# A change to a kernel

A Trainium2 kernel in Tile for eight cores. Each change is traced through the code before it is run; then its result is given, and at the end why.

## The inputs

From the reference program:

~~~python
D_MODEL = 1024
BATCH = 1
SEQ = 1024
DEPTH = 1
GRID_W = 64
HG_HEADS = 4
HG_DK = 128
HG_DV = 128
HG_W = HG_HEADS * HG_DK
HG_CHUNK = 64
AT_HEADS = 8
AT_KV_HEADS = 2
AT_GROUP = AT_HEADS // AT_KV_HEADS
AT_HD = 64
AT_W = AT_HEADS * AT_HD
AT_KV_W = AT_KV_HEADS * AT_HD
Q_BLOCK = 128
ROPE_THETA = 10000.0
ROPE_AXIS_DIM = AT_HD // 2
D_FF = 2816
CONV_W = 3
EPS = 1e-6
IN_SIZES = (HG_W, HG_W, HG_W, HG_W, HG_W,
            AT_W, AT_KV_W, AT_KV_W,
            D_MODEL, D_MODEL)
D_IN = int(sum(IN_SIZES))
IN_SPLITS = tuple(int(v) for v in np.cumsum(IN_SIZES)[:-1])
kernel_name = "hybrid_hgrn2_gqa2drope_convffn_encoder"
_first_inputs = setup_float32
_narrow_inputs = setup_float32
~~~

The reference program's inputs, by name, type and shape, before any split over the cores:

~~~text
x: bfloat16 [1, 1024, 1024]
norm1_g: bfloat16 [1, 1024]
w_in: bfloat16 [1, 1024, 5376]
hg_lb_fwd: bfloat16 [2, 512]
hg_lb_bwd: bfloat16 [2, 512]
hg_onorm_g: bfloat16 [1, 128]
q_norm_g: bfloat16 [1, 64]
k_norm_g: bfloat16 [1, 64]
w_branch_a: bfloat16 [1, 512, 1024]
w_branch_b: bfloat16 [1, 512, 1024]
w_out: bfloat16 [1, 1024, 1024]
norm2_g: bfloat16 [1, 1024]
w_up: bfloat16 [1, 1024, 5632]
conv_w: bfloat16 [1, 3, 5632]
conv_b: bfloat16 [1, 5632]
w_down: bfloat16 [1, 2816, 1024]
~~~

## The kernel

This version passes the check below.

~~~python
from contextlib import ExitStack
import ml_dtypes
import numpy as np
import concourse.bass as bass
from concourse import mybir
BF = mybir.dt.bfloat16
FH = mybir.dt.float16
F32 = mybir.dt.float32
U8 = mybir.dt.uint8
AF = mybir.ActivationFunctionType
OP = mybir.AluOpType
AX = mybir.AxisListType
EPS = 1e-6
GROUPS = [list(range(8))]
def input_shard_spec():
    return {}
def _tables():
    bf = ml_dtypes.bfloat16
    eye = np.eye(128, dtype=np.float32)
    perm = np.stack([eye, eye[::-1]]).astype(bf)
    pos = np.arange(1024)
    inv = 10000.0 ** (-np.arange(0, 32, 2, dtype=np.float32) / 32.0)
    trig = []
    for d in range(2):
        t = pos if d == 0 else 1023 - pos
        cols = []
        for p in (t // 64, t % 64):
            ang = p.astype(np.float32)[:, None] * inv[None, :]
            cols.append((np.cos(ang), np.sin(ang)))
        cos = np.concatenate([cols[0][0], cols[0][0], cols[1][0], cols[1][0]], axis=1)
        sin = np.concatenate([-cols[0][1], cols[0][1], -cols[1][1], cols[1][1]], axis=1)
        cs = np.stack([cos, sin], axis=1)
        trig.append(cs.reshape(8, 128, 128).transpose(1, 0, 2).reshape(128, 1024))
    trig = np.stack(trig).astype(np.float16)
    hm = np.ones((8, 130), np.float32)
    hm[0, 0] = 0
    hm[7, 129] = 0
    core = np.concatenate([hm, (np.arange(8) % 2)[:, None].astype(np.float32)], axis=1).astype(bf)
    p = np.arange(128)
    amask = ((p[:, None] <= p[None, :]) & (p[:, None] // 64 == p[None, :] // 64)).astype(np.uint8)
    return perm, trig, core, amask
def kernel(tc, ins, outs):
    nc = tc.nc
    out = outs[0]
    pid = nc.partition_id()
    dirv = pid % 2
    head = pid // 2
    kvh = pid // 4
    perm_np, trig_np, core_np, amask_np = _tables()
    perm_d = nc.inline_tensor(perm_np, "c_perm")
    trig_d = nc.inline_tensor(trig_np, "c_trig")
    core_d = nc.inline_tensor(core_np, "c_core")
    amask_d = nc.inline_tensor(amask_np, "c_amask")
    x = ins["x"][0]
    w_in = ins["w_in"][0]
    w_up = ins["w_up"][0]
    w_down = ins["w_down"][0]
    V, S, G, T, Y = nc.vector, nc.scalar, nc.gpsimd, nc.tensor, nc.sync
    with ExitStack() as es:
        P = es.enter_context(tc.sbuf_pool(name="P", bufs=1))
        W = es.enter_context(tc.sbuf_pool(name="W", bufs=10))
        esP = ExitStack()
        PS = esP.enter_context(tc.psum_pool(name="PS", bufs=1))
        NB = {"s1": 2, "s2": 2, "pv": 1, "b1": 2, "gx": 1}
        def bank(shape, name="pb", tag="b1"):
            return PS.tile(shape, F32, name=name, tag=tag, bufs=NB[tag])
        esA = ExitStack()
        A = esA.enter_context(tc.sbuf_pool(name="A", bufs=1))
        esX = ExitStack()
        X = esX.enter_context(tc.sbuf_pool(name="X", bufs=1))
        perm = P.tile([128, 128], BF, name="perm")
        ident = P.tile([128, 128], BF, name="ident")
        S.dma_start(out=perm[:], in_=perm_d[bass.ds(dirv, 1), :, :].rearrange("a p f -> p (a f)"))
        S.dma_start(out=ident[:], in_=perm_d[0])
        xt = [X.tile([128, 1024], BF, name="xt%d" % i) for i in range(8)]
        win = X.tile([128, 8, 576], BF, name="win")
        def xload(i):
            Y.dma_start(out=xt[i][:], in_=x[bass.ds((dirv * (7 - 2 * i) + i) * 128, 128), :])
        def wcols(dst0, off, n):
            Y.dma_start(out=win[:, :, dst0:dst0 + n],
                        in_=w_in[:, bass.ds(off, n)].rearrange("(k p) c -> p k c", p=128))
        for i in range(4):
            xload(i)
        wcols(256, 2560 + pid * 64, 64)
        wcols(320, 3072 + kvh * 64, 64)
        wcols(384, 512 + head * 128, 128)
        wcols(512, 3200 + kvh * 64, 64)
        for i in range(4, 8):
            xload(i)
        wcols(0, 1024 + dirv * 512 + head * 128, 128)
        wcols(128, head * 128, 128)
        vrow = P.tile([128, 3, 128], BF, name="vrow")
        V.memset(vrow[0:32, 0, :], 0.0)
        epsc = P.tile([128, 1], F32, name="epsc")
        V.memset(epsc[:], EPS)
        S.dma_start(out=vrow[0:8, 0, :], in_=ins["norm1_g"][0].rearrange("(r f) -> r f", f=128))
        S.preload_act_table_set("natural_log_exp_and_others")
        G.dma_start(out=vrow[16:18, 0, :], in_=ins["hg_lb_fwd"][:, bass.ds(head * 128, 128)])
        G.dma_start(out=vrow[18:20, 0, :], in_=ins["hg_lb_bwd"][:, bass.ds(head * 128, 128)])
        G.dma_start(out=vrow[20:21, 0, :], in_=ins["hg_onorm_g"][:, :])
        G.dma_start(out=vrow[8:16, 0, :], in_=ins["norm2_g"][0].rearrange("(r f) -> r f", f=128))
        gqk = P.tile([128, 2, 64], BF, name="gqk")
        G.dma_start(out=gqk[:, 0, :], in_=ins["q_norm_g"][0:1, :].to_broadcast([128, 64]))
        G.dma_start(out=gqk[:, 1, :], in_=ins["k_norm_g"][0:1, :].to_broadcast([128, 64]))
        trig = A.tile([128, 8, 2, 64], FH, name="trig")
        G.dma_start(out=trig[:], in_=trig_d[bass.ds(dirv, 1), :, :].rearrange("a p (t c d) -> p (a t) c d", t=8, c=2))
        corec = P.tile([128, 131], BF, name="corec")
        G.dma_start(out=corec[:], in_=core_d[bass.ds(pid, 1), :].to_broadcast([128, 131]))
        amask = P.tile([128, 128], U8, name="amask")
        G.dma_start(out=amask[:], in_=amask_d[:, :])
        G.dma_start(out=vrow[0:44, 1, :], in_=ins["conv_w"][0, 0].rearrange("(r f) -> r f", f=128))
        G.dma_start(out=vrow[44:88, 1, :], in_=ins["conv_w"][0, 1].rearrange("(r f) -> r f", f=128))
        G.dma_start(out=vrow[0:44, 2, :], in_=ins["conv_w"][0, 2].rearrange("(r f) -> r f", f=128))
        G.dma_start(out=vrow[44:88, 2, :], in_=ins["conv_b"][0].rearrange("(r f) -> r f", f=128))
        xo = X.tile([128, 1024], BF, name="xo")
        xh = X.tile([2, 1024], BF, name="xh")
        Y.dma_start(out=xo[:], in_=x[bass.ds(pid * 128, 128), :])
        Y.dma_start(out=xh[0:1, :], in_=x[bass.ds((pid * 128 + 1023) % 1024, 1), :])
        Y.dma_start(out=xh[1:2, :], in_=x[bass.ds((pid * 128 + 128) % 1024, 1), :])
        def wtile():
            return W.tile([128, 4096], BF, name="wt", tag="wt")
        gp = []
        for i in range(5):
            t = wtile()
            tv = t[:].rearrange("p (k c) -> p k c", k=8)
            c0 = 2048 if i == 0 else 3328 + (i - 1) * 512
            Y.dma_start(out=tv, in_=w_in[:, c0:c0 + 512].rearrange("(k p) c -> p k c", p=128))
            gp.append(tv)
        wa = wtile()[:].rearrange("p (k c) -> p k c", k=4)
        Y.dma_start(out=wa, in_=ins["w_branch_a"][0].rearrange("(k p) c -> p k c", p=128))
        wb = []
        wbv = ins["w_branch_b"][0].rearrange("(j o p) c -> o p j c", o=2, p=64)
        for o in range(2):
            t = wtile()[:].rearrange("p (k c) -> p k c", k=4)
            Y.dma_start(out=t[0:64], in_=wbv[o])
            wb.append(t)
        wo = []
        for o in range(2):
            t = wtile()[:].rearrange("p (k c) -> p k c", k=4)
            Y.dma_start(out=t, in_=ins["w_out"][0][o * 512:(o + 1) * 512, :].rearrange("(k p) c -> p k c", p=128))
            wo.append(t)
        wu, wd = [None] * 11, [None] * 6
        def load_up(i, t):
            t = t.rearrange("p (k g c) -> p k g c", k=8, g=2)
            for g in range(2):
                c0 = g * 2816 + i * 256
                Y.dma_start(out=t[:, :, g, :], in_=w_up[:, c0:c0 + 256].rearrange("(k p) c -> p k c", p=128))
            wu[i] = t
        def load_down(i, t):
            n = 4 if i < 5 else 2
            t = t.rearrange("p (k c) -> p k c", k=4)
            Y.dma_start(out=t[:, 0:n], in_=w_down[i * 512:i * 512 + n * 128, :].rearrange("(k p) c -> p k c", p=128))
            wd[i] = t
        ffn_order = []
        for i in range(6):
            ffn_order += [(load_up, 2 * i)] + ([(load_up, 2 * i + 1)] if i < 5 else []) + [(load_down, i)]
        onesm = P.tile([128, 128], BF, name="onesm")
        G.memset(onesm[:], 1.0 / 1024)
        onesh = P.tile([128, 128], BF, name="onesh")
        G.memset(onesh[:], 1.0 / 128)
        rmask = A.tile([128, 1024], BF, name="rmask")
        G.memset(rmask[:], 1.0)
        G.memset(rmask[:].rearrange("p (n c) -> p n c", c=64)[:, :, 0:1], 0.0)
        def rsqrt(dst, src, scale=1.0):
            S.activation(dst, src, AF.Ln, scale=scale, bias=epsc[:])
            S.activation(dst, dst, AF.Exp, scale=-0.5)
        uT = P.tile([128, 8, 1024], FH, name="uT", tag="uT")
        stat = A.tile([128, 16], F32, name="stat")
        permr = A.tile([128, 8, 128], FH, name="permr")
        vec = P.tile([128, 24], F32, name="vec")
        g1c, g2c, onc = vec[:, 0:8], vec[:, 8:16], vec[:, 20:21]
        corf = P.tile([128, 131], F32, name="corf")
        hmask, dflag = corf[:, 0:130], corf[:, 130:131]
        lbd = P.tile([128, 8], F32, name="lbd")
        lb, omlb, nomlb = lbd[:, 4:5], lbd[:, 5:6], lbd[:, 6:7]
        sg = A.tile([128, 1024], F32, name="sg")
        qh = A.tile([128, 1024], BF, name="qh")
        tok = A.tile([128, 8, 384], FH, name="tok")
        G.memset(tok[:, :, 320:384], 1.0)
        def sq_act(i):
            jk = A.tile([128, 1024], BF, name="jka", tag="ep")
            S.activation(jk[:], xt[i][:], AF.Square, accum_out=stat[:, i:i + 1])
        def sq_dve(i):
            jk = A.tile([128, 1024], BF, name="jkv", tag="en")
            V.scalar_tensor_tensor(out=jk[:], in0=xt[i][:], scalar=1.0, in1=xt[i][:],
                                   op0=OP.mult, op1=OP.mult, accum_out=stat[:, i:i + 1])
        def rs(i, n):
            rsqrt(stat[:, 8 + i:8 + i + n], stat[:, i:i + n], 1.0 / 1024)
            for ii in range(i, i + n):
                V.tensor_scalar(out=permr[:, ii, :], in0=perm[:], scalar1=stat[:, 8 + ii:9 + ii], scalar2=None, op0=OP.mult)
        def tr(hf):
            for k in range(8):
                pt = bank([128, 512], "tps", "s1" if k % 2 else "s2")
                for q in range(4):
                    T.matmul(pt[:, q * 128:(q + 1) * 128], lhsT=xt[hf * 4 + q][:, k * 128:(k + 1) * 128],
                             rhs=permr[:, hf * 4 + q, :], start=True, stop=True)
                dst = uT[:, k, hf * 512:(hf + 1) * 512]
                if k % 2 == 0:
                    S.activation(dst, pt[:], AF.Copy, scale=g1c[:, k:k + 1])
                else:
                    V.tensor_scalar(out=dst, in0=pt[:], scalar1=g1c[:, k:k + 1], scalar2=None, op0=OP.mult)
        def tokproj(i):
            pp = bank([128, 320], "pp")
            for k in range(8):
                T.matmul(pp[:], lhsT=uT[:, k, i * 128:(i + 1) * 128], rhs=win[:, k, 256:576], start=(k == 0), stop=(k == 7))
            S.activation(tok[:, i, 0:320], pp[:], AF.Copy)
        def proj(hf, w0, tag):
            pf = bank([128, 512], "pf", tag)
            for k in range(8):
                T.matmul(pf[:], lhsT=win[:, k, w0:w0 + 128], rhs=uT[:, k, hf * 512:(hf + 1) * 512],
                         start=(k == 0), stop=(k == 7))
            return pf
        with tc.manual_schedule(engines={mybir.EngineType.Activation, mybir.EngineType.DVE, mybir.EngineType.PE}):
            sq_act(0)
            sq_dve(1)
            sq_act(2)
            vps = bank([128, 32], "vps", "gx")
            T.matmul(vps[:, 0:32], lhsT=vrow[0:32, 0, :], rhs=ident[0:32, 0:32], start=True, stop=True)
            sq_dve(3)
            V.tensor_copy(out=vec[:], in_=vps[:, 0:24])
            rs(0, 4)
            tr(0)
            sq_act(4)
            sq_dve(5)
            tokproj(0)
            tokproj(1)
            sq_act(6)
            sq_dve(7)
            rs(4, 4)
            tokproj(2)
            V.tensor_copy(out=corf[:], in_=corec[:])
            V.tensor_sub(out=lbd[:, 0:1], in0=vec[:, 16:17], in1=vec[:, 17:18])
            V.tensor_sub(out=lbd[:, 1:2], in0=vec[:, 18:19], in1=vec[:, 19:20])
            V.tensor_sub(out=lbd[:, 2:3], in0=lbd[:, 1:2], in1=lbd[:, 0:1])
            V.scalar_tensor_tensor(out=lbd[:, 4:5], in0=lbd[:, 2:3], scalar=dflag, in1=lbd[:, 0:1], op0=OP.mult, op1=OP.add)
            V.tensor_scalar(out=lbd[:, 5:6], in0=lbd[:, 4:5], scalar1=-1.0, scalar2=None, op0=OP.mult)
            tr(1)
            tokproj(3)
        def sigmoid_exp(dst, src, tmp, scale=-1.0):
            S.activation(tmp, src, AF.Exp, scale=scale)
            S.activation(tmp, tmp, AF.Ln, bias=1.0)
            S.activation(dst, tmp, AF.Exp, scale=-1.0)
        sigmoid_exp(lbd[:, 4:6], lbd[:, 4:6], lbd[:, 0:2])
        V.tensor_scalar(out=lbd[:, 6:7], in0=lbd[:, 5:6], scalar1=-1.0, scalar2=None, op0=OP.mult)
        gl = A.tile([128, 1024], F32, name="gl", tag="gl")
        for hf in range(2):
            sl = slice(hf * 512, (hf + 1) * 512)
            pf = proj(hf, 0, "gx" if hf else "pv")
            sigmoid_exp(sg[:, sl], pf[:], gl[:, sl])
        for i in range(4, 8):
            tokproj(i)
        xT = P.tile([128, 8, 130], BF, name="xT")
        for q in range(4):
            pt = bank([128, 2, 128], "xtp", "gx")
            for j in range(2):
                k = q * 2 + j
                T.matmul(pt[:, j, :], lhsT=xo[:, k * 128:(k + 1) * 128], rhs=ident[:], start=True, stop=True)
            S.activation(xT[:, q * 2:q * 2 + 2, 1:129], pt[:], AF.Copy)
        pt = bank([128, 8, 2], "xhp", "gx")
        for k in range(8):
            T.matmul(pt[:, k, :], lhsT=xh[0:2, k * 128:(k + 1) * 128], rhs=ident[0:2, 0:2], start=True, stop=True)
        S.activation(xT[:, :, 0:130:129], pt[:], AF.Copy)
        def rms_T(pool, src, gcol, dst, mask=None, eng=V):
            sq = pool.tile([128, 8, 130], BF, name="rsq", tag="rsq")
            S.activation(sq[:], src[:], AF.Square)
            G.tensor_tensor(out=dst[:], in0=src[:], in1=gcol.unsqueeze(2).to_broadcast([128, 8, 130]), op=OP.mult)
            ps = bank([128, 130], "rps", "gx")
            for k in range(8):
                T.matmul(ps[:], lhsT=onesm[:], rhs=sq[:, k, :], start=(k == 0), stop=(k == 7))
            r = pool.tile([128, 130], F32, name="rst", tag="rst")
            rsqrt(r[:], ps[:])
            if mask is not None:
                V.tensor_tensor(out=r[:], in0=r[:], in1=mask, op=OP.mult)
            eng.tensor_tensor(out=dst[:], in0=dst[:], in1=r[:].unsqueeze(1).to_broadcast([128, 8, 130]), op=OP.mult)
        uO = P.tile([128, 8, 130], FH, name="uO")
        rms_T(X, xT, g1c, uO, eng=G)
        cg = A.tile([128, 8, 2, 64], FH, name="cg")
        sgn = A.tile([128, 8, 2, 64], FH, name="sgn")
        for c in range(2):
            G.tensor_tensor(out=cg[:, :, c, :], in0=trig[:, :, 0, :],
                            in1=gqk[:, c:c + 1, :].to_broadcast([128, 8, 64]), op=OP.mult)
            for ax in range(2):
                for hh in range(2):
                    d0 = ax * 32 + hh * 16
                    s0 = ax * 32 + (1 - hh) * 16
                    G.tensor_tensor(out=sgn[:, :, c, d0:d0 + 16], in0=trig[:, :, 1, d0:d0 + 16],
                                    in1=gqk[:, c:c + 1, s0:s0 + 16].to_broadcast([128, 8, 16]), op=OP.mult)
        qT = A.tile([65, 1024], FH, name="qT")
        kT = A.tile([65, 1024], FH, name="kT")
        G.memset(kT[64:65, :], 1.0)
        for hf in range(2):
            ts = slice(hf * 4, hf * 4 + 4)
            qk = tok[:, ts, 0:128]
            qsq = A.tile([128, 4, 128], BF, name="qsq", tag="qsq", bufs=2)
            V.tensor_tensor(out=qsq[:], in0=qk, in1=qk, op=OP.mult)
            qms = A.tile([128, 8], F32, name="qms", tag="qms", bufs=2)
            V.tensor_reduce(out=qms[:], in_=qsq[:].rearrange("p t (c d) -> p (t c) d", d=64), axis=AX.X, op=OP.add)
            rsqrt(qms[:], qms[:], 1.0 / 64)
            qm2 = qms[:].rearrange("p (t c) -> p t c", c=2)
            V.tensor_scalar(out=qm2[:, :, 0:1], in0=qm2[:, :, 0:1], scalar1=0.125, scalar2=None, op0=OP.mult)
            qn = A.tile([128, 4, 128], FH, name="qn", tag="qn", bufs=2)
            V.tensor_tensor(out=qn[:].rearrange("p t (c d) -> p t c d", d=64),
                            in0=qk.rearrange("p t (c d) -> p t c d", d=64),
                            in1=qm2.unsqueeze(3).to_broadcast([128, 4, 2, 64]), op=OP.mult)
            r1 = A.tile([128, 4, 128], FH, name="r1", tag="r1", bufs=2)
            V.tensor_tensor(out=r1[:], in0=qn[:], in1=cg[:, ts].rearrange("p t c d -> p t (c d)"), op=OP.mult)
            r2 = A.tile([128, 4, 128], FH, name="r2", tag="qsq", bufs=2)
            qn5 = qn[:].rearrange("p t (x h d) -> p (t x) h d", h=2, d=16)
            r25 = r2[:].rearrange("p t (x h d) -> p (t x) h d", h=2, d=16)
            sg5 = sgn[:, ts].rearrange("p t c (x h d) -> p (t c x) h d", h=2, d=16)
            for hh in range(2):
                V.tensor_tensor(out=r25[:, :, hh, :], in0=qn5[:, :, 1 - hh, :], in1=sg5[:, :, hh, :], op=OP.mult)
            qr = A.tile([128, 4, 128], FH, name="qr", tag="qn", bufs=2)
            V.tensor_tensor(out=qr[:], in0=r1[:], in1=r2[:], op=OP.add)
            for c, dstt in ((1, kT), (0, qT)):
                pt = bank([64, 512], "qkp", "s1" if c else "s2")
                for j in range(4):
                    T.matmul(pt[:, j * 128:(j + 1) * 128], lhsT=qr[:, j, c * 64:(c + 1) * 64], rhs=ident[:],
                             start=True, stop=True)
                S.activation(dstt[0:64, hf * 512:(hf + 1) * 512], pt[:], AF.Copy)
        S.activation(gl[:], sg[:], AF.Ln, scale=omlb, bias=lb)
        kk = A.tile([128, 1024], BF, name="kk")
        G.tensor_scalar(out=kk[:], in0=sg[:], scalar1=nomlb, scalar2=omlb, op0=OP.mult, op1=OP.add)
        bc = A.tile([128, 1024], F32, name="bc")
        V.tensor_tensor_scan(out=bc[:], data0=rmask[:], data1=gl[:], initial=0.0, op0=OP.mult, op1=OP.add)
        b3 = bc[:].rearrange("p (n c) -> p n c", c=64)
        bm = A.tile([128, 16, 64], F32, name="bm", tag="gl")
        V.tensor_tensor(out=bm[:], in0=b3, in1=b3[:, :, 31:32].to_broadcast([128, 16, 64]), op=OP.subtract)
        al = A.tile([128, 16], F32, name="al")
        V.tensor_tensor(out=al[:, 0:15].unsqueeze(2), in0=bm[:, 0:15, 63:64], in1=b3[:, 1:16, 31:32], op=OP.add)
        S.activation(al[:, 0:15], al[:, 0:15], AF.Exp)
        ep = A.tile([128, 1024], BF, name="ep", tag="ep")
        en = A.tile([128, 1024], BF, name="en", tag="en")
        bmf = bm[:].rearrange("p n c -> p (n c)")
        S.activation(en[:], bmf, AF.Exp, scale=-1.0)
        kd = A.tile([128, 1024], BF, name="kd")
        V.tensor_tensor(out=kd[:], in0=kk[:], in1=en[:], op=OP.mult)
        for hf in range(2):
            sl = slice(hf * 512, (hf + 1) * 512)
            pq = proj(hf, 128, "gx" if hf else "pv")
            sq_ = A.tile([128, 512], F32, name="sq_", tag="ep" if hf else "sq_")
            sigmoid_exp(sq_[:], pq[:], sq_[:])
            V.tensor_tensor(out=qh[:, sl], in0=pq[:], in1=sq_[:], op=OP.mult)
        S.activation(ep[:], bmf, AF.Exp)
        qd = A.tile([128, 1024], BF, name="qd")
        V.tensor_tensor(out=qd[:], in0=qh[:], in1=ep[:], op=OP.mult)
        esX.close()
        PT = esA.enter_context(tc.sbuf_pool(name="PT", bufs=1))
        nmx = PT.tile([128, 8, 2], F32, name="nmx")
        nmr = PT.tile([128, 8], F32, name="nmr")
        nmb = PT.tile([128, 8], FH, name="nmb")
        aT = PT.tile([64, 1026], BF, name="aT")
        G.memset(aT[:, 0:1026:1025], 0.0)
        rden = PT.tile([64, 1024], F32, name="rden")
        def pass1(hq):
            for i in range(hq * 4, hq * 4 + 4):
                for hf in range(2):
                    ps = bank([128, 512], "smax", "s1")
                    T.matmul(ps[:], lhsT=qT[0:64, i * 128:(i + 1) * 128],
                             rhs=kT[0:64, hf * 512:(hf + 1) * 512], start=True, stop=True)
                    V.tensor_reduce(out=nmx[:, i, hf:hf + 1], in_=ps[:], axis=AX.X, op=OP.max)
            ts = slice(hq * 4, hq * 4 + 4)
            V.tensor_reduce(out=nmr[:, ts], in_=nmx[:, ts, :], axis=AX.X, op=OP.max)
            V.tensor_scalar(out=nmb[:, ts], in0=nmr[:, ts], scalar1=-1.0, scalar2=None, op0=OP.mult)
            pm = bank([128, 512], "pm", "s2")
            for j in range(4):
                i = hq * 4 + j
                T.matmul(pm[64:65, j * 128:(j + 1) * 128], lhsT=nmb[:, i:i + 1], rhs=ident[:], start=True, stop=True)
            S.activation(qT[64:65, hq * 512:(hq + 1) * 512], pm[64:65, :], AF.Copy)
        last_exp = [None]
        def pass2(hq):
            sl = slice(hq * 512, (hq + 1) * 512)
            pv = bank([128, 512], "pv%d" % hq, "pv")
            for kt in range(8):
                ps = bank([128, 512], "sexp", "s2")
                T.matmul(ps[:], lhsT=kT[:, kt * 128:(kt + 1) * 128], rhs=qT[:, sl], start=True, stop=True)
                pe = PT.tile([128, 512], FH, name="pe", tag="pe", bufs=6)
                S.activation(pe[:], ps[:], AF.Exp)
                T.matmul(pv[:], lhsT=tok[:, kt, 256:384], rhs=pe[:], start=(kt == 0), stop=(kt == 7))
            S.activation(rden[:, sl], pv[64:128, :], AF.Ln)
            last_exp[0] = S.activation(rden[:, sl], rden[:, sl], AF.Exp, scale=-1.0).ins
            V.tensor_tensor(out=aT[:, 1 + hq * 512:1 + (hq + 1) * 512], in0=pv[0:64, :], in1=rden[:, sl], op=OP.mult)
        def hgrn_intra():
            kdT = PT.tile([128, 8, 128], BF, name="kdT")
            for q in range(2):
                pt = bank([128, 4, 128], "kdp")
                for j in range(4):
                    i = q * 4 + j
                    T.matmul(pt[:, j, :], lhsT=kd[:, i * 128:(i + 1) * 128], rhs=ident[:], start=True, stop=True)
                S.activation(kdT[:, q * 4:q * 4 + 4, :], pt[:], AF.Copy)
            asb = PT.tile([128, 8, 128], BF, name="asb")
            G.memset(asb[:], 0.0)
            for q in range(2):
                pa = bank([128, 4, 128], "pa")
                for j in range(4):
                    sl = slice((q * 4 + j) * 128, (q * 4 + j + 1) * 128)
                    T.matmul(pa[:, j, :], lhsT=kd[:, sl], rhs=qd[:, sl], start=True, stop=True)
                V.copy_predicated(out=asb[:, q * 4:q * 4 + 4, :], mask=amask[:].unsqueeze(1).to_broadcast([128, 4, 128]), data=pa[:])
            return kdT, asb
        def hgrn_state(kdT, asb):
            tn = PT.tile([128, 16, 128], BF, name="tn")
            wprev = None
            for q in range(2):
                pu = [bank([128, 4, 128], "pu%d" % o) for o in range(2)]
                for j in range(8):
                    n = q * 8 + j
                    if n < 15:
                        hp = (n % 2) * 64
                        T.matmul(pu[n % 2][:, j // 2, :], lhsT=kdT[hp:hp + 64, n // 2, :], rhs=tok[hp:hp + 64, n // 2, 128:256],
                                 start=True, stop=True)
                for j in range(8):
                    n = q * 8 + j
                    if n == 15:
                        continue
                    wst = PT.tile([128, 128], F32, name="wst", tag="wst", bufs=5)
                    if n == 0:
                        V.tensor_copy(out=wst[:], in_=pu[0][:, 0, :])
                    else:
                        V.scalar_tensor_tensor(out=wst[:], in0=wprev[:], scalar=al[:, n - 1:n], in1=pu[n % 2][:, j // 2, :],
                                               op0=OP.mult, op1=OP.add)
                    if n % 2:
                        G.tensor_scalar(out=tn[:, n + 1, :], in0=wst[:], scalar1=al[:, n:n + 1], scalar2=None, op0=OP.mult)
                    else:
                        S.activation(tn[:, n + 1, :], wst[:], AF.Copy, scale=al[:, n:n + 1])
                    wprev = wst
            oT = PT.tile([128, 1026], BF, name="oT")
            G.memset(oT[:, 0:1026:1025], 0.0)
            for hf in range(2):
                po = bank([128, 512], "po")
                for j in range(4):
                    i = hf * 4 + j
                    T.matmul(po[:, j * 128:(j + 1) * 128], lhsT=tok[:, i, 128:256], rhs=asb[:, i, :],
                             start=(j == 0), stop=False, skip_group_check=True)
                for j in range(8):
                    n = hf * 8 + j
                    if n:
                        T.matmul(po[:, j * 64:(j + 1) * 64], lhsT=tn[:, n, :], rhs=qd[:, n * 64:(n + 1) * 64],
                                 start=False, stop=(j == 7), skip_group_check=True)
                S.activation(oT[:, 1 + hf * 512:1 + (hf + 1) * 512], po[:], AF.Copy)
            return oT
        pass1(0)
        kdT, asb = hgrn_intra()
        pass2(0)
        pass1(1)
        oT = hgrn_state(kdT, asb)
        pass2(1)
        snd = P.tile([128, 8, 130], BF, name="snd")
        recv = P.tile([128, 8, 130], BF, name="recv")
        sndb = P.tile([64, 8, 130], BF, name="sndb")
        recvb = P.tile([64, 8, 130], BF, name="recvb")
        for sn, rc, src, eng in ((snd, recv, oT, G), (sndb, recvb, aT, V)):
            for i in range(8):
                slot = dirv * (7 - 2 * i) + i
                eng.tensor_copy(out=sn[:, bass.ds(slot, 1), :], in_=src[:, i * 128:i * 128 + 130].unsqueeze(1))
            with tc.collective(replica_groups=GROUPS, shared_outs=[rc[:]], sems=1) as cc:
                (rsem,) = cc.sems
                inc = cc.remote_dma_broadcast_einops(rc[:], sn[:], remote_sem=rsem, rearrange="R p S f -> S p R f")
                cc.wait_inc(rsem, inc, acquire=[rc[:]])
        vps = bank([128, 176], "vps2", "gx")
        T.matmul(vps[:, 0:88], lhsT=vrow[0:88, 1, :], rhs=ident[0:88, 0:88], start=True, stop=True)
        T.matmul(vps[:, 88:176], lhsT=vrow[0:88, 2, :], rhs=ident[0:88, 0:88], start=True, stop=True)
        cvec = P.tile([128, 176], F32, name="cvec")
        V.tensor_copy(out=cvec[:], in_=vps[:])
        cwc = [cvec[:, 0:44], cvec[:, 44:88], cvec[:, 88:132]]
        cbc = cvec[:, 132:176]
        graw = P.tile([128, 20, 130], BF, name="graw")
        gsig = P.tile([128, 20, 130], BF, name="gsig")
        og = P.tile([128, 4, 130], BF, name="og")
        for i in range(5):
            for c2 in range(2):
                pg = bank([128, 2, 130], "pg", "gx")
                for j in range(2):
                    c = c2 * 2 + j
                    for k in range(8):
                        T.matmul(pg[:, j, :], lhsT=gp[i][:, k, c * 128:(c + 1) * 128], rhs=uO[:, k, :],
                                 start=(k == 0), stop=(k == 7))
                gs = slice(i * 4 + c2 * 2, i * 4 + c2 * 2 + 2)
                S.activation(graw[:, gs, :], pg[:], AF.Copy)
        esA.close()
        esP.close()
        PS = es.enter_context(tc.psum_pool(name="PB", bufs=1))
        NB = {"b1": 5, "gx": 1, "pd": 2}
        ut2 = P.tile([128, 2, 4096], BF, name="ut2", tag="uT")
        W2 = es.enter_context(tc.sbuf_pool(name="W2", bufs=5))
        for i, (ld, a) in enumerate(ffn_order):
            if i < 2:
                ld(a, ut2[:, i, :])
            elif 7 <= i < 12:
                ld(a, W2.tile([128, 4096], BF, name="wt2", tag="wt2")[:])
            else:
                ld(a, wtile()[:])
        B = es.enter_context(tc.sbuf_pool(name="B", bufs=1))
        with tc.manual_schedule(engines={mybir.EngineType.Activation}):
            oh = B.tile([128, 4, 130], BF, name="oh")
            rv = recv[:].rearrange("p (h d) f -> p h d f", d=2)
            V.tensor_tensor(out=oh[:], in0=rv[:, :, 0, 0:130], in1=rv[:, :, 1, 129::-1], op=OP.add)
            osq = B.tile([128, 4, 130], BF, name="osq")
            S.activation(osq[:], oh[:], AF.Square)
            ors = B.tile([128, 4, 130], F32, name="ors")
            oa = B.tile([128, 4, 130], BF, name="oa")
            for q in range(2):
                ps = bank([128, 2, 130], "ops")
                T.matmul(ps[:], lhsT=onesh[:], rhs=osq[:, q * 2:q * 2 + 2, :], start=True, stop=True)
                rsqrt(ors[:, q * 2:q * 2 + 2, :], ps[:])
            S.activation(gsig[:], graw[:], AF.Sigmoid)
            S.preload_act_table_set("natural_log_exp_and_others")
            V.scalar_tensor_tensor(out=og[:], in0=graw[:, 0:4, :], scalar=onc, in1=gsig[:, 0:4, :], op0=OP.mult, op1=OP.mult)
            sga, sgb = gsig[:, 4:12, :], gsig[:, 12:20, :]
            ohg = B.tile([128, 4, 130], BF, name="ohg")
            V.tensor_tensor(out=ohg[:], in0=oh[:], in1=og[:], op=OP.mult)
            V.tensor_tensor(out=oa[:], in0=ohg[:], in1=ors[:], op=OP.mult)
            mT = B.tile([128, 8, 130], BF, name="mT")
            for c2 in range(4):
                pb_ = bank([128, 2, 130], "yb")
                for j in range(2):
                    c = c2 * 2 + j
                    for s in range(8):
                        rhs = recvb[:, s, :] if s % 2 == 0 else recvb[:, s, 129::-1]
                        T.matmul(pb_[:, j, :], lhsT=wb[s % 2][0:64, s // 2, c * 128:(c + 1) * 128], rhs=rhs,
                                 start=(s == 0), stop=(s == 7))
                pa_ = bank([128, 2, 130], "ya")
                for j in range(2):
                    c = c2 * 2 + j
                    for k in range(4):
                        T.matmul(pa_[:, j, :], lhsT=wa[:, k, c * 128:(c + 1) * 128], rhs=oa[:, k, :],
                                 start=(k == 0), stop=(k == 3))
                tb = B.tile([128, 2, 130], F32, name="tb", tag="tb", bufs=2)
                V.tensor_tensor(out=tb[:], in0=pb_[:], in1=sgb[:, c2 * 2:c2 * 2 + 2, :], op=OP.mult)
                ta = B.tile([128, 2, 130], F32, name="ta", tag="ta", bufs=2)
                V.tensor_tensor(out=ta[:], in0=pa_[:], in1=sga[:, c2 * 2:c2 * 2 + 2, :], op=OP.mult)
                V.tensor_tensor(out=mT[:, c2 * 2:c2 * 2 + 2, :], in0=ta[:], in1=tb[:], op=OP.add)
            x2 = B.tile([128, 8, 130], F32, name="x2")
            x2b = B.tile([128, 8, 128], BF, name="x2b")
            for c2 in range(4):
                ps = bank([128, 2, 130], "wo")
                for j in range(2):
                    c = c2 * 2 + j
                    for k in range(8):
                        T.matmul(ps[:, j, :], lhsT=wo[k // 4][:, k % 4, c * 128:(c + 1) * 128], rhs=mT[:, k, :],
                                 start=(k == 0), stop=(k == 7))
                V.tensor_tensor(out=x2[:, c2 * 2:c2 * 2 + 2, :], in0=ps[:], in1=xT[:, c2 * 2:c2 * 2 + 2, :], op=OP.add)
                G.tensor_copy(out=x2b[:, c2 * 2:c2 * 2 + 2, :], in_=x2[:, c2 * 2:c2 * 2 + 2, 1:129])
            hn = B.tile([128, 8, 130], FH, name="hn")
            rms_T(B, x2, g2c, hn, mask=hmask)
            S.preload_act_table_set("silu_and_others")
        hh_ = B.tile([128, 22, 128], BF, name="hh")
        def down(j, hf):
            T.matmul(pd[hf][:], lhsT=hh_[:, j, :], rhs=wd[j // 4][:, j % 4, hf * 512:(hf + 1) * 512],
                     start=False, stop=(j == 21), skip_group_check=True)
        pd = [bank([128, 512], "pd%d" % hf, "pd") for hf in range(2)]
        for hf in range(2):
            for c in range(4):
                T.matmul(pd[hf][:, c * 128:(c + 1) * 128], lhsT=x2b[:, hf * 4 + c, :], rhs=ident[:],
                         start=(c == 0), stop=False, skip_group_check=True)
        for j in range(22):
            ps = bank([128, 2, 130], "up")
            for g in range(2):
                for k in range(8):
                    T.matmul(ps[:, g, :], lhsT=wu[j // 2][:, k, g, (j % 2) * 128:(j % 2) * 128 + 128], rhs=hn[:, k, :],
                             start=(k == 0), stop=(k == 7))
            cv = []
            for g in range(2):
                ct = g * 22 + j
                c0 = B.tile([128, 128], F32, name="c0", tag="c0", bufs=4)
                S.activation(c0[:], ps[:, g, 0:128], AF.Identity, scale=cwc[0][:, ct:ct + 1], bias=cbc[:, ct:ct + 1])
                c1 = B.tile([128, 128], F32, name="c1", tag="c1", bufs=4)
                V.scalar_tensor_tensor(out=c1[:], in0=ps[:, g, 1:129], scalar=cwc[1][:, ct:ct + 1], in1=c0[:],
                                       op0=OP.mult, op1=OP.add)
                c2 = B.tile([128, 128], F32, name="c2", tag="c2", bufs=4)
                V.scalar_tensor_tensor(out=c2[:], in0=ps[:, g, 2:130], scalar=cwc[2][:, ct:ct + 1], in1=c1[:],
                                       op0=OP.mult, op1=OP.add)
                cv.append(c2)
            sl_ = B.tile([128, 128], F32, name="sl_", tag="sl_", bufs=3)
            S.activation(sl_[:], cv[1][:], AF.Silu)
            G.tensor_tensor(out=hh_[:, j, :], in0=cv[0][:], in1=sl_[:], op=OP.mult)
            down(j, 0)
        osb = B.tile([128, 2, 512], BF, name="osb")
        everyt = P.tile([128, 2, 8, 512], BF, name="every", tag="uT")
        everyh = [everyt[:, hf] for hf in range(2)]
        outv = out[0].rearrange("(r p) f -> p r f", p=128)
        for hf in range(2):
            if hf == 1:
                for j in range(22):
                    down(j, 1)
            if hf == 0:
                S.activation(osb[:, 0, :], pd[0][:], AF.Copy)
            else:
                V.tensor_copy(out=osb[:, 1, :], in_=pd[1][:])
            eh = everyh[hf]
            with tc.collective(replica_groups=GROUPS, shared_outs=[eh], sems=1) as cc:
                (rs,) = cc.sems
                inc = cc.remote_dma_broadcast_einops(eh, osb[:, hf, :], remote_sem=rs, repeat="R p f -> S p R f")
                cc.wait_inc(rs, inc, acquire=[eh])
            Y.dma_start(out=outv[:, :, hf * 512:(hf + 1) * 512], in_=eh)
~~~

## The check

Each version is built for the chip and then run in the instruction-level simulator with its race detector on. The run must end, and the outputs must be finite and agree with the reference within bounds. A version can fail by a data race, a semaphore race, a deadlock, NaN or inf, wrong values, a read of memory that it has not written, or a refusal by the build. The simulator fills memory that was never written with NaN and refuses most reads of bytes that still belong to an earlier tile. Tile gives a tile its slot at its first write; tiles of one tag take their slots in the order in which the code first writes them, while other ready work may be reordered; a deadlock over slots is found when the kernel is built.

## Change 1, to the kernel above

~~~diff
--- before.py
+++ after.py
@@ -274,6 +274,13 @@
             eng.tensor_tensor(out=dst[:], in0=dst[:], in1=r[:].unsqueeze(1).to_broadcast([128, 8, 130]), op=OP.mult)
         uO = P.tile([128, 8, 130], FH, name="uO")
         rms_T(X, xT, g1c, uO, eng=G)
+        vps = bank([128, 176], "vps2", "gx")
+        T.matmul(vps[:, 0:88], lhsT=vrow[0:88, 1, :], rhs=ident[0:88, 0:88], start=True, stop=True)
+        T.matmul(vps[:, 88:176], lhsT=vrow[0:88, 2, :], rhs=ident[0:88, 0:88], start=True, stop=True)
+        cvec = P.tile([128, 176], F32, name="cvec")
+        S.activation(cvec[:], vps[:], AF.Copy)
+        cwc = [cvec[:, 0:44], cvec[:, 44:88], cvec[:, 88:132]]
+        cbc = cvec[:, 132:176]
         cg = A.tile([128, 8, 2, 64], FH, name="cg")
         sgn = A.tile([128, 8, 2, 64], FH, name="sgn")
         for c in range(2):
@@ -343,9 +350,27 @@
             V.tensor_tensor(out=qh[:, sl], in0=pq[:], in1=sq_[:], op=OP.mult)
         S.activation(ep[:], bmf, AF.Exp)
         qd = A.tile([128, 1024], BF, name="qd")
-        V.tensor_tensor(out=qd[:], in0=qh[:], in1=ep[:], op=OP.mult)
+        G.tensor_tensor(out=qd[:], in0=qh[:], in1=ep[:], op=OP.mult)
         esX.close()
         PT = esA.enter_context(tc.sbuf_pool(name="PT", bufs=1))
+        graw = P.tile([128, 20, 130], BF, name="graw")
+        gsig = P.tile([128, 20, 130], BF, name="gsig")
+        og = P.tile([128, 4, 130], BF, name="og")
+        def gate_units():
+            for i in range(5):
+                for c2 in range(2):
+                    pg = bank([128, 2, 130], "pg", "gx")
+                    for j in range(2):
+                        c = c2 * 2 + j
+                        for k in range(8):
+                            T.matmul(pg[:, j, :], lhsT=gp[i][:, k, c * 128:(c + 1) * 128], rhs=uO[:, k, :],
+                                     start=(k == 0), stop=(k == 7))
+                    gs = slice(i * 4 + c2 * 2, i * 4 + c2 * 2 + 2)
+                    S.activation(graw[:, gs, :], pg[:], AF.Copy)
+                    yield
+        units = gate_units()
+        def fill():
+            next(units, None)
         nmx = PT.tile([128, 8, 2], F32, name="nmx")
         nmr = PT.tile([128, 8], F32, name="nmr")
         nmb = PT.tile([128, 8], FH, name="nmb")
@@ -359,6 +384,8 @@
                     T.matmul(ps[:], lhsT=qT[0:64, i * 128:(i + 1) * 128],
                              rhs=kT[0:64, hf * 512:(hf + 1) * 512], start=True, stop=True)
                     V.tensor_reduce(out=nmx[:, i, hf:hf + 1], in_=ps[:], axis=AX.X, op=OP.max)
+                if i not in (0, 1):
+                    fill()
             ts = slice(hq * 4, hq * 4 + 4)
             V.tensor_reduce(out=nmr[:, ts], in_=nmx[:, ts, :], axis=AX.X, op=OP.max)
             V.tensor_scalar(out=nmb[:, ts], in0=nmr[:, ts], scalar1=-1.0, scalar2=None, op0=OP.mult)
@@ -423,6 +450,8 @@
                     else:
                         S.activation(tn[:, n + 1, :], wst[:], AF.Copy, scale=al[:, n:n + 1])
                     wprev = wst
+                    if j % 4 == 3:
+                        fill()
             oT = PT.tile([128, 1026], BF, name="oT")
             G.memset(oT[:, 0:1026:1025], 0.0)
             for hf in range(2):
@@ -456,26 +485,6 @@
                 (rsem,) = cc.sems
                 inc = cc.remote_dma_broadcast_einops(rc[:], sn[:], remote_sem=rsem, rearrange="R p S f -> S p R f")
                 cc.wait_inc(rsem, inc, acquire=[rc[:]])
-        vps = bank([128, 176], "vps2", "gx")
-        T.matmul(vps[:, 0:88], lhsT=vrow[0:88, 1, :], rhs=ident[0:88, 0:88], start=True, stop=True)
-        T.matmul(vps[:, 88:176], lhsT=vrow[0:88, 2, :], rhs=ident[0:88, 0:88], start=True, stop=True)
-        cvec = P.tile([128, 176], F32, name="cvec")
-        V.tensor_copy(out=cvec[:], in_=vps[:])
-        cwc = [cvec[:, 0:44], cvec[:, 44:88], cvec[:, 88:132]]
-        cbc = cvec[:, 132:176]
-        graw = P.tile([128, 20, 130], BF, name="graw")
-        gsig = P.tile([128, 20, 130], BF, name="gsig")
-        og = P.tile([128, 4, 130], BF, name="og")
-        for i in range(5):
-            for c2 in range(2):
-                pg = bank([128, 2, 130], "pg", "gx")
-                for j in range(2):
-                    c = c2 * 2 + j
-                    for k in range(8):
-                        T.matmul(pg[:, j, :], lhsT=gp[i][:, k, c * 128:(c + 1) * 128], rhs=uO[:, k, :],
-                                 start=(k == 0), stop=(k == 7))
-                gs = slice(i * 4 + c2 * 2, i * 4 + c2 * 2 + 2)
-                S.activation(graw[:, gs, :], pg[:], AF.Copy)
         esA.close()
         esP.close()
         PS = es.enter_context(tc.psum_pool(name="PB", bufs=1))
~~~

### Trace

1. The diff, hunk by hunk.
 - Hunk 1 moves the `vps2` block up, right after `rms_T(X, xT, g1c, uO, eng=G)`: PSUM tag `gx` (one slot), tile `cvec`. The evacuation changes from `V.tensor_copy` to `S.activation(cvec[:], vps[:], AF.Copy)`.
 - Hunk 2 moves the `qd` multiply from V to G. It creates `graw`, `gsig` and `og` earlier, and wraps the gate projections in a generator `gate_units` with one `yield` per `(i, c2)`. `fill()` is `next(units, None)`.
 - Hunk 3 adds, in `pass1`, `if i not in (0, 1): fill()`.
 - Hunk 4 adds, in `hgrn_state`, `if j % 4 == 3: fill()` after `wprev = wst`.
 - Hunk 5 removes the old `vps2` block and the old ten-trip gate loop after the collectives.

2. Hunk 1, operands. `vrow[0:88, 1, :]` is written by the two G DMAs of `conv_w` into rows 0:44 and 44:88. `vrow[0:88, 2, :]` gets `conv_w[0, 2]` and `conv_b` in the same way. All four are issued near the top, long before the new position, and Tile orders a matmul after writes of the tile it reads. `ident` is loaded in the opening lines. Contraction over 88 partitions gives an output of [128, 88], which the two column halves hold as 176 fp32, or 704 bytes, inside one 2 KiB bank.
 Does the second `start=True` spoil the first half? It clears bits over the bank, not data, and the first matmul is already a complete group, so its values stay. The evacuation is ScalarE reading PSUM and writing fp32 SBUF, which the Trainium skill's PSUM page allows for that engine. `cvec` keeps its name and its slices for `cwc` and `cbc`, so the FFN readers find it.

3. Hunk 1, the `gx` slot. Before it, `gx` is used by `vps`, `pf` (hf=1), four `xtp`, `xhp`, and `rps` inside `rms_T`. After it come `pq` at hf=1, then the `pg` tiles. Each holder is read by an instruction written before the next holder's first write: `rps` by `rsqrt`, `vps2` by the Copy, `pq` by `sigmoid_exp` and the multiply into `qh`. No `gx` holder waits for something issued after a later holder, so no slot cycle forms here.

4. Hunk 2, `qd` on G. Operands `qh`, `ep` and `qd` are BF tiles in SBUF pool `A`, so no PSUM is touched and GpSimd may run it. `ep` is written by `S.activation(ep[:], bmf, AF.Exp)` just above; `qh` by the two V multiplies. Its readers are the matmuls in `hgrn_intra` and `hgrn_state`, which Tile makes wait. The cross-engine waits are Tile's to generate. Closed.

5. Hunk 2, the generator's inputs. `gp[i]` tiles are weights in pool `W`, loaded once near the top; the later `wtile()` calls that reuse those slots come after `esP.close()`, past all the fills. `uO` is in `P` and complete by the `rms_T` call. `pg` is [128, 2, 130] fp32, 1040 bytes, in one bank. The two `j` groups run one after the other, each with `start` at k=0, so the second start clears bits of a finished group only. The read by `S.activation(graw[:, gs, :], ...)` comes before the next unit's first write to `gx`.

6. Does interleaving on PE create a cycle? A unit inside `pass1` needs `gx` and the S Copy; `pass1` itself uses `s1` and `s2`. A unit inside `hgrn_state` needs `gx` while that function holds `pu0` and `pu1` in `b1` (two slots). The Copy into `graw` depends on nothing from `b1`, and the scan steps depend on nothing from `gx`. No cycle.

7. How many units run? The old loop made 5 × 2 = 10 trips, writing `graw` chunks 0:2, 2:4, up to 18:20. The n-th `next` runs the body of unit n−1 up to its `yield`, so ten calls are needed.
 `pass1(0)`: i runs 0, 1, 2, 3; calls at i=2 and i=3. That is 2 (the `if` sits at the level of `for hf`, once per i).
 `pass1(1)`: i runs 4 to 7; four calls. Running total 6.

8. `hgrn_state`, q=0: j=3 (n=3) and j=7 (n=7) call `fill`, total 8. For q=1: j=3 gives n=11, a call, total 9. At j=7, n = 8 + 7 = 15, and the loop body opens with `if n == 15: continue`. The new `if j % 4 == 3` stands below that line, after `wprev = wst`, so this trip never reaches it. The total is 9.

9. Does any other line drain the generator? `units` appears only in `next(units, None)`, and `fill` is called at only the two places. `hgrn_state` is called once, `pass1` twice, and `pass2` and `hgrn_intra` have no call. Hunk 5 deletes the old loop and puts nothing in its place. So unit 9, with i=4, c2=1 and `gs = slice(18, 20)`, never issues its matmuls or its Copy.

10. Who reads those bytes? `S.activation(gsig[:], graw[:], AF.Sigmoid)` reads all 20 chunks. `graw[:, 18:20, :]` has no writer under that name anywhere. The read therefore covers 260 bf16 elements per partition that the kernel never wrote for this tile. Depending on where the tile lands they hold the NaN fill or bytes of an earlier tile. Downstream, `sgb[:, 6:8, :]` feeds `tb` at c2=3, then `mT` and, through `w_out`, everything.

11. Remaining places, briefly. `og` and `gsig` change only in when the handles are made; their writers stay later. `graw` is written in order within its own chunks, with no overlap between units. The removed V evacuation took with it only its own dependency on `vps`.

12. Weighing. The moves of `cvec` and `qd` hold, and the slot order holds. The missing tenth unit is certain on every schedule, and first met at the Sigmoid over the whole of `graw`. The forecast is a read of never-written memory; NaN spreading to the output is the same fault seen later.

Verdict before the run: it reads memory that it has not written, or goes out of bounds (chance of passing: 3 in 100).

### Result

The version read memory that it had not written, or went out of bounds.

~~~text
concourse.bass_interp.WorkerFailure: Worker process crashed during simulation: 1 (exit code 1), 2 (exit code 1), 3 (exit code 1), 4 (exit code 1), 5 (exit code 1), 6 (exit code 1), 7 (exit code 1), 8 (exit code 1)
Worker 1 raised RuntimeError: Attempt to read data for sbuf tensor graw_623 (id: 87) accessed memory that's partially uninitialized
(The other workers' errors are in this exception's `raised`, and on stderr.)
~~~

## Trying a fix

Steps 8 to 10 found it: at n = 15 the `continue` skips the tenth `fill()`, so `graw[:, 18:20, :]` stays unwritten. The message's "partially uninitialized" `graw_623` is that tile. The repair must issue unit 9; a call before `continue` keeps the intended spacing.

~~~diff
--- before.py
+++ after.py
@@ -439,4 +439,5 @@
                     n = q * 8 + j
                     if n == 15:
+                        fill()
                         continue
                     wst = PT.tile([128, 128], F32, name="wst", tag="wst", bufs=5)
~~~

Two calls in `pass1(0)`, four in `pass1(1)` and four in `hgrn_state` now make ten, so all 20 chunks of `graw` are written before the Sigmoid. The added unit uses `gx`, whose preceding holder is read by a Copy, and needs nothing from `b1`; no tile is added. The remaining risk is a fault behind the Sigmoid that the crash hid, but the code there is that of the passing kernel. Chance of passing: 94 in 100.

The patched version passed the check.

The run confirms the cure: the tenth unit is issued and the check passes; the patched version was not run on a chip. Nothing of the change is undone. The forecast's "no tile is added" is not exact: unit 9 makes one more `pg` tile, in the single `gx` slot, so no slot is added. By the code, a drain after `pass2(1)` would also serve. The pass does not prove each hunk alone.

## Why change 1 failed

The rule that decides is the check's own: no read of memory that the version has not written. Before the change the plain loop ran all ten trips ahead of the Sigmoid, whatever the scan loop skipped.

A chip would be harmed too: by the code the tenth gate unit is never computed, and leftover bytes pass through `gsig` into `sgb`, `tb` and `mT`. Which values result was not run on a chip.

The trace in hindsight. Steps 7 to 9 decided it, and the recount agrees with them: 2 + 4 + 3 = 9 calls against 10 units. Step 10's size holds as well, 2 × 130 = 260 elements per partition, and its `sgb[:, 6:8, :]` matches `gsig[:, 12:20, :]`. The run stopped at the read.

To carry over. When a loop becomes a generator advanced from inside other loops, count the calls that are actually reached, any `continue` above the call included, against the units it yields, and look for a drain before the first read of anything that the remaining units write.
